# A change to a kernel

A Trainium2 kernel in raw Bass. Each change is traced through the code before it is run; then its result is given, and at the end why.

## The inputs

From the reference program:

~~~python
D_MODEL = 1024
BATCH = 1
SEQ = 512
DEPTH = 2
MEM_LEN = 256
HEAD_DIM = 64
DA_HEADS = 4
DA_V_DIM = 2 * HEAD_DIM
GQ_HEADS = 8
GQ_KV_HEADS = 2
GQ_REP = GQ_HEADS // GQ_KV_HEADS
MX_HEADS = 4
MX_HEAD_DIM = 128
BRANCH_W = 512
N_BRANCHES = 3
GRID_W = 64
ROPE_THETA = 10000.0
Q_BLOCK = 128
NORM_EPS = 1e-6
N_GROUPS = 4
EXPERTS_PER_GROUP = 8
N_EXPERTS = N_GROUPS * EXPERTS_PER_GROUP
TOP_K = 2
D_EXPERT = 512
MOE_BLOCK = 128
IN_WIDTHS = (DA_HEADS * 2 * HEAD_DIM,
             DA_HEADS * 2 * HEAD_DIM,
             DA_HEADS * DA_V_DIM,
             GQ_HEADS * HEAD_DIM,
             GQ_KV_HEADS * HEAD_DIM,
             GQ_KV_HEADS * HEAD_DIM,
             MX_HEADS * MX_HEAD_DIM,
             N_BRANCHES * D_MODEL)
D_IN = sum(IN_WIDTHS)
kernel_name = 'hybrid_diffattn_axialgqa_memxattn_hiermoe'
F32 = jnp.float32
_drawn_inputs = setup_inputs
def setup_inputs(seed: int = 0) -> dict:
    key = jax.random.key(seed)
    ks = jax.random.split(key, 32)
    def nrm(k, shape, scale):
        return jax.random.normal(k, shape, F32) * scale
    def gain(k, shape):
        return 1.0 + 0.02 * jax.random.normal(k, shape, F32)
    D = D_MODEL
    return {
        'x': nrm(ks[0], (BATCH, SEQ, D), 1.0),
        'mem': nrm(ks[1], (BATCH, MEM_LEN, D), 1.0),
        'mem_norm_g': gain(ks[2], (D,)),
        'w_mem_kv': nrm(ks[3], (D, 2 * MX_HEADS * MX_HEAD_DIM), D ** -0.5),
        'norm1_g': gain(ks[4], (DEPTH, D)),
        'w_in': nrm(ks[5], (DEPTH, D, D_IN), D ** -0.5),
        'lam_q1': nrm(ks[6], (DEPTH, HEAD_DIM), 0.1),
        'lam_k1': nrm(ks[7], (DEPTH, HEAD_DIM), 0.1),
        'lam_q2': nrm(ks[8], (DEPTH, HEAD_DIM), 0.1),
        'lam_k2': nrm(ks[9], (DEPTH, HEAD_DIM), 0.1),
        'subln_g': gain(ks[10], (DEPTH, DA_V_DIM)),
        'q_norm_g': gain(ks[11], (DEPTH, HEAD_DIM)),
        'k_norm_g': gain(ks[12], (DEPTH, HEAD_DIM)),
        'w_up_a': nrm(ks[13], (DEPTH, BRANCH_W, D), BRANCH_W ** -0.5),
        'w_up_b': nrm(ks[14], (DEPTH, BRANCH_W, D), BRANCH_W ** -0.5),
        'w_up_c': nrm(ks[15], (DEPTH, BRANCH_W, D), BRANCH_W ** -0.5),
        'w_out': nrm(ks[16], (DEPTH, D, D), D ** -0.5),
        'norm2_g': gain(ks[17], (DEPTH, D)),
        'w_router_group': nrm(ks[18], (DEPTH, D, N_GROUPS), D ** -0.5),
        'b_router_group': nrm(ks[19], (DEPTH, N_GROUPS), 0.01),
        'w_router_expert': nrm(ks[20], (DEPTH, D, N_EXPERTS), D ** -0.5),
        'b_router_expert': nrm(ks[21], (DEPTH, N_EXPERTS), 0.01),
        'w_exp_gate': nrm(ks[22], (DEPTH, N_EXPERTS, D, D_EXPERT), D ** -0.5),
        'w_exp_up': nrm(ks[23], (DEPTH, N_EXPERTS, D, D_EXPERT), D ** -0.5),
        'w_exp_down': nrm(ks[24], (DEPTH, N_EXPERTS, D_EXPERT, D), D_EXPERT ** -0.5),
        'final_norm_g': gain(ks[25], (D,)),
    }
def setup_inputs(seed=0):
    import zlib
    import numpy as np
    out = dict(_drawn_inputs(seed))
    spreads = {}
    factors = {'mem_norm_g': 4.774,
     'q_norm_g': 5.048,
     'k_norm_g': 5.954,
     'b_router_group': 4.12,
     'b_router_expert': 3.202,
     'final_norm_g': 7.845,
     'lam_q2': 4.334,
     'subln_g': 2.837}
    for name, (base, spread) in spreads.items():
        noise = np.random.default_rng([zlib.crc32(name.encode()), seed]).standard_normal(out[name].shape)
        drawn = base * np.exp(spread * noise) if base else spread * noise
        out[name] = __import__('jax').numpy.asarray(drawn.astype(out[name].dtype))
    for name, factor in factors.items():
        out[name] = (out[name] * factor).astype(out[name].dtype)
    return out
~~~

## The kernel

This version passes the check below. Parts that the changes do not touch are left out, as marked.

~~~python
import math
from contextlib import ExitStack
import numpy as np
import concourse.bass as bass
from concourse import mybir
F32 = mybir.dt.float32
F32R = mybir.dt.float32r
I32 = mybir.dt.int32
ALU = mybir.AluOpType
ACT = mybir.ActivationFunctionType
AX = mybir.AxisListType
P = 128
D = 1024
SEQ = 512
DEPTH = 2
MEM = 256
HD = 64
GRID_W = 64
EPS = 1e-6
NG, EPG = 4, 8
NE = NG * EPG
TOPK = 2
FE = 512
KT = D // P
TT = SEQ // P
SLOTS = SEQ * TOPK
CAP = 96
MAXOV = SLOTS // CAP
NSMALL = 13 * DEPTH + 9
QW = 256
NQ = SLOTS // QW
AQ, AK, AV, BQ, BK, BV, CQ, GL = 0, 512, 1024, 1536, 2048, 2176, 2304, 2816
RING = 6
MEM_SLOTS = (5, 4)
DENSE_PANELS = (
    ("in", AQ, 512, "dv", 8), ("in", AK, 512, "dv", 8), ("in", AV, 512, "da", 8),
# ... lines 37 to 43 left out
ND = len(DENSE_PANELS)
PANEL_AT = {n: j for j, n in enumerate(("aq", "ak", "av", "gate0", "", "up0", "bq", "bkv", "gate1", "", "up1",
                                        "cq", "gate2", "", "up2", "out0", "out1")) if n}
PER_DV = sum(n for *_, kind, n in DENSE_PANELS if kind == "dv")
PER_DA = sum(n for *_, kind, n in DENSE_PANELS if kind == "da")
FIRST_DA = 6
UPS_DV = [sum(p[4] for p in DENSE_PANELS[:PANEL_AT[f"up{br}"] + 1] if p[3] == "dv") for br in range(3)]
CW = 256
CHUNKS = [(j, c) for j, p in enumerate(DENSE_PANELS) for c in range(p[2] // CW)]
NC = len(CHUNKS)
def used_after(l, j, c=None):
    kind, n = DENSE_PANELS[j][3:]
    before = sum(p[4] for p in DENSE_PANELS[:j] if p[3] == kind)
    parts = max(DENSE_PANELS[j][2] // CW, 1)
    return kind, (PER_DV * l if kind == "dv" else FIRST_DA + PER_DA * l) + before + n * (parts if c is None else c + 1) // parts
DRING = 2
PARTS_SLOT, LOW_SLOT, GATE_SLOT = 2, 4, 5
EXPERT_SLOTS = ((5, 1, 0), (3, 2, 4))
OVER_SLOTS = (5, 3, 2)
def dense_slot(l, j):
    slot = j % DRING
    return slot, l * len(range(slot, ND, DRING)) + j // DRING + 1
ITEMS = [(br, j, t) for br in range(3) for j in (range(4) if br < 2 else range(2)) for t in range(TT)]
BRANCH_ITEMS = [[n for n, it in enumerate(ITEMS) if it[0] == br] for br in range(3)]
NI = len(ITEMS)
def build(nc, a, out):
    with ExitStack() as ctx:
        return _build(nc, ctx, a, out)
def _build(nc, ctx, a, out):
    def sem(name):
        return ctx.enter_context(nc.semaphore(name))
    def sb(name, shape, dt=F32):
        return ctx.enter_context(nc.sbuf_tensor(name, shape, dt))
    KB = 1024
# ... lines 78 to 82 left out
    ring = [nc.alloc_sbuf_tensor_at(f"ring{i}", [P, 4096], F32, offset=ring_base + i * 16 * KB) for i in range(RING)]
    xres = sb("xres", [P, TT, D])
# ... lines 85 to 95 left out
    gcols = sb("gcols", [P, 2 * DEPTH + 1, KT])
# ... lines 97 to 120 left out
    wts = sb("wts", [P, 2, TT])
    def at(name, shape, kb, dt=F32):
        size = 4 * int(np.prod(shape[1:]))
        assert kb * KB + size <= arena_kb * KB, name
        return nc.alloc_sbuf_tensor_at(name, shape, dt, offset=base + int(kb * KB))
# ... lines 126 to 136 left out
    wH = [nc.alloc_sbuf_tensor_at(f"wH{i}", [P, KT, CW], F32R, offset=ring_base + (PARTS_SLOT + i) * 16 * KB) for i in range(2)]
    wL = [nc.alloc_sbuf_tensor_at(f"wL{i}", [P, KT, CW], F32R, offset=ring_base + ((PARTS_SLOT + i) * 16 + 8) * KB) for i in range(2)]
# ... lines 139 to 162 left out
    gath = at("gath", [P, 2 * TT, D], 16)
# ... lines 164 to 182 left out
    bank = [ctx.enter_context(nc.psum_tensor(f"bank{i}", [P, 512], F32)) for i in range(8)]
    ybuf = nc.dram_tensor("ybuf", [SLOTS + CAP, D], F32, kind="Internal").ap()
    consts_in = sem("consts_in")
    x_in = sem("x_in")
    mem_in = sem("mem_in")
    ident_in = sem("ident_in")
    mem_gain_in = sem("mem_gain_in")
    const_made = sem("const_made")
    mem_w_in = [sem(f"mem_w_in{i}") for i in range(2)]
    loaded = [sem(f"loaded{i}") for i in range(DRING)]
    high_done = sem("high_done")
    split_done = sem("split_done")
    exp_loaded = [sem(f"exp_loaded{i}") for i in range(RING)]
    ss_done = sem("ss_done")
    std_done = sem("std_done")
    xn_ready = sem("xn_ready")
    nt_done = sem("nt_done")
    nt_out = sem("nt_out")
    dv_done = sem("dv_done")
    dv_free = sem("dv_free")
    da_done = sem("da_done")
    da_free = sem("da_free")
# ... lines 205 to 236 left out
    gate_done = sem("gate_done")
    silu_done = sem("silu_done")
    up_done = sem("up_done")
# ... lines 240 to 246 left out
    ov = [{n: sem(f"ov_{n}{l}") for n in ("l0", "l1", "l2", "gate", "silu", "up", "hid", "steps", "high", "split", "down", "yout", "store", "over")}
          for l in range(DEPTH)]
    y_all = sem("y_all")
    gathered = [sem(f"gathered{i}") for i in range(2 * TT)]
    combined = sem("combined")
    fin = sem("fin")
    out_sem = sem("out_sem")
    vs = sem("vs")
    asm = sem("asm")
    lam_d = sem("lam_d")
    lam_e = sem("lam_e")
    fing_in = sem("fing_in")
    fing = at("fing", [P, D], 48)
    yfin = at("yfin", [P, 2, D], 52)
    block = ctx.enter_context(nc.Block())
    def wait(eng, s, n):
        if not isinstance(n, int) or n > 0:
            eng.wait_ge(s, n)
    def used(l, j, c=None):
        kind, n = used_after(l, j, c)
        return (dv_done if kind == "dv" else da_done), n
    def panel_free(l, j):
        if DENSE_PANELS[j][0] == "up":
            return used(l, j)
        return split_done, NC * l + sum(q <= j for q, _ in CHUNKS)
    def slot_free(l, s):
        if s == GATE_SLOT:
            return dv_free, PER_DV * l + UPS_DV[2]
        if s == LOW_SLOT:
            return used(l, ND - 1)
        if s >= PARTS_SLOT:
            return used(l, *CHUNKS[max(n for n in range(NC) if n % 2 == s - PARTS_SLOT)])
        return panel_free(l, max(j for j in range(ND) if j % DRING == s))
    def wide(t, c):
        return t[:, 0:KT * c].rearrange("p (k c) -> p k c", k=KT)
    @block.sync
    def _(sp):
        def col(v, n):
            return v.rearrange("(k p) -> p k", p=P)
        def dense_load(l, j):
            kind, c0, width = DENSE_PANELS[j][:3]
            s, _ = dense_slot(l, j)
            if kind == "in":
                dst, src = wide(ring[s], width), a["w_in"][l, :, c0:c0 + width].rearrange("(k p) c -> p k c", p=P)
            elif kind == "out":
                dst, src = wide(ring[s], width), a["w_out"][l, :, c0:c0 + width].rearrange("(k p) c -> p k c", p=P)
            else:
                w = (a["w_up_a"], a["w_up_b"], a["w_up_c"])[c0]
                dst, src = ring[s][:].rearrange("p (k c) -> p k c", k=4), w[l].rearrange("(k p) c -> p k c", p=P)
            sp.dma_start(dst, src).then_inc(loaded[s], 16)
        sp.dma_start(memx[:], a["mem"].rearrange("b (t p) d -> p (b t) d", p=P)).then_inc(mem_in, 16)
        sp.dma_start(ident[:], a["ident"]).then_inc(ident_in, 16)
        sp.dma_start(gcols[:, 2 * DEPTH, :], col(a["mem_norm_g"], KT), allow_slow_non_contiguous=True).then_inc(mem_gain_in, 16)
        for n in range(2):
            sp.dma_start(wide(ring[MEM_SLOTS[n]], 512), a["w_mem_kv"][:, n * 512:(n + 1) * 512].rearrange(
                "(k p) c -> p k c", p=P)).then_inc(mem_w_in[n], 16)
        dense_load(0, 0)
        sp.dma_start(xres[:], a["x"].rearrange("b (t p) d -> p (b t) d", p=P)).then_inc(x_in, 16)
        small = []
        def load(dst, src):
            small.append(sp.dma_start(dst, src, allow_slow_non_contiguous=True).then_inc(consts_in, 16))
        for l in range(DEPTH):
            load(gcols[:, 2 * l, :], col(a["norm1_g"][l], KT))
# ... lines 310 to 329 left out
        dense_load(0, 1)
        def dense_loads(l, js):
            for j in js:
                if j >= DRING:
                    sp.wait_ge(*panel_free(l, j - DRING))
                else:
                    sp.wait_ge(down_split, 4 * (NE * l - 1))
                dense_load(l, j)
        for l in range(DEPTH):
            dense_loads(l, range(DRING, ND))
            def expert_loads(i):
                for b in range(2):
                    e = 2 * i + b
                    ei = slice(e, e + 1) if isinstance(e, int) else bass.ds(e, 1)
                    for k, w in enumerate((a["w_exp_gate"], a["w_exp_up"], a["w_exp_down"])):
                        s = EXPERT_SLOTS[b][k]
                        if isinstance(i, int):
                            sp.wait_ge(*slot_free(l, s))
                        else:
                            E = NE * l + e - 2
                            sp.wait_ge(*((gate_done, E + 1), (up_done, 2 * E + 2), (down_split, 4 * E + 4))[k])
                        sp.dma_start(ring[s][:].rearrange("p (k c) -> p k c", c=w.shape[3]),
                                     w[l, ei].rearrange("e (k p) c -> p (e k) c", p=P)).then_inc(exp_loaded[s], 16)
            expert_loads(0)
            with sp.Fori(1, NE // 2) as i:
                expert_loads(i)
            if l + 1 < DEPTH:
                dense_loads(l + 1, range(DRING))
            sp.wait_ge(up_done, 2 * NE * (l + 1))
            sp.wait_ge(tab_ready, l + 1)
            nov = sp.value_load(ovn[0:1, 0:1], min_val=0, max_val=MAXOV)
            with sp.If(nov > 0):
                with sp.Fori(0, nov) as i:
                    e = sp.value_load(ove[0:1, bass.ds(i, 1)], min_val=0, max_val=NE - 1)
                    for k, w in enumerate((a["w_exp_gate"], a["w_exp_up"], a["w_exp_down"])):
                        s = OVER_SLOTS[k]
                        o = ov[l]
                        sp.wait_ge(*((o["gate"], i + 1), (o["up"], 2 * i + 2), (o["down"], 4 * i + 4))[k])
                        sp.dma_start(ring[s][:].rearrange("p (k c) -> p k c", c=w.shape[3]),
                                     w[l, bass.ds(e, 1)].rearrange("e (k p) c -> p (e k) c", p=P)
                                     ).then_inc(ov[l][f"l{k}"], 16)
            sp.nop()
        for t in range(TT):
            sp.wait_ge(fin, t + 1)
            sp.dma_start(out[0, t * P:(t + 1) * P, :], yfin[:, t % 2, :]).then_inc(out_sem, 16)
            sp.wait_ge(out_sem, 16 * (t + 1))
    @block.gpsimd
    def _(pool):
        for l in range(DEPTH):
            if l:
                pool.wait_ge(ov[l - 1]["over"], 1)
            for n, (j, ch) in enumerate(CHUNKS):
                if n >= 2:
                    pool.wait_ge(*used(l, *CHUNKS[n - 2]))
                s, count = dense_slot(l, j)
                pool.wait_ge(loaded[s], 16 * count)
                w = wide(ring[s], DENSE_PANELS[j][2])[:, :, ch * CW:(ch + 1) * CW]
                pool.tensor_copy(wH[n % 2][:], w).then_inc(high_done, 1)
                pool.wait_ge(high_done, NC * l + n + 1)
                pool.tensor_tensor(wL[n % 2][:], w, wH[n % 2][:].bitcast(F32), ALU.subtract).then_inc(split_done, 1)
            pool.wait_ge(y_all, l + 1)
            for t in range(TT):
                for j in range(2):
                    pool.indirect_dma_start(
                        out=gath[:, 2 * t + j, :], out_offset=None, in_=ybuf[0:SLOTS, :],
                        in_offset=bass.IndirectOffsetOnAxis(ap=desti[:, j, t:t + 1], axis=0),
                    ).then_inc(gathered[2 * t + j], 16)
        pool.wait_ge(combined, DEPTH * TT)
        pool.dma_start(fing[:], a["final_norm_g"].rearrange("(o d) -> o d", o=1).broadcast_to([P, D])).then_inc(fing_in, 16)
    all_consts = 16 * NSMALL
    norm_tiles = {"mem": 0}
    for l in range(DEPTH):
        norm_tiles["n1", l] = 2 + 8 * l
        norm_tiles["n2", l] = 2 + 8 * l + 4
    norm_tiles["fin"] = 2 + 8 * DEPTH
    @block.tensor
    def _(pe):
        cnt_ = {"dv": 0, "da": 0, "tr": 0, "perm": 0, "chunk": 0}
        def chunk():
            n = cnt_["chunk"]
            cnt_["chunk"] += 1
            pe.wait_ge(split_done, n + 1)
            return wH[n % NC % 2], wL[n % NC % 2]
        def product(dst, lhs, rhs, k):
            (lH, lL), (rH, rL) = lhs, rhs
            pe.matmul(dst, lH, rH, start=(k == 0), stop=False)
            pe.matmul(dst, lH, rL, start=False, stop=False)
            return pe.matmul(dst, lL, rH, start=False, stop=(k == KT - 1))
        def dense(kind, lhs, rhs, n, cols):
            c = cnt_[kind]
            cnt_[kind] += 1
            done, free, b = (dv_done, dv_free, 0) if kind == "dv" else (da_done, da_free, 2)
            wait(pe, free, c - 1)
            for k in range(n):
                mm = pe.matmul(bank[b + c % 2][:, 0:cols], lhs(k), rhs(k), start=(k == 0), stop=(k == n - 1))
            return mm.then_inc(done, 1)
        def split_dense(kind, lhs, rhs, cols):
            c = cnt_[kind]
            cnt_[kind] += 1
            done, free, b = (dv_done, dv_free, 0) if kind == "dv" else (da_done, da_free, 2)
            wait(pe, free, c - 1)
            for k in range(KT):
                mm = product(bank[b + c % 2][:, 0:cols], lhs(k), rhs(k), k)
            mm.then_inc(done, 1)
        def norm_transposes(key, tiles):
            g0 = norm_tiles[key]
            for t in tiles:
                g = g0 + t
                pe.wait_ge(xn_ready, g + 1)
                wait(pe, nt_out, g - 1)
                for k in range(KT):
                    tr = pe.transpose(bank[4 + 2 * (g % 2) + k // 4][:, (k % 4) * P:(k % 4 + 1) * P],
                                      xn[:, g % 2, k * P:(k + 1) * P], ident[:])
                tr.then_inc(nt_done, 1)
        def head_transposes():
            r = cnt_["tr"]
            cnt_["tr"] += 1
            pe.wait_ge(rope_ready, r + 1)
            wait(pe, tr_out, r - 1)
            for k in range(2):
                tr = pe.transpose(bank[4 + r % 2][:, k * P:(k + 1) * P], roped[:, r % 2, k * P:(k + 1) * P], ident[:])
            tr.then_inc(tr_done, 1)
        def by_tokens(kind, chunks, between):
            for ch in range(chunks):
                H, L = chunk()
                for t in range(TT):
                    tok = slice(t * P, (t + 1) * P)
                    split_dense(kind, lambda k: (hH[:, k, tok], hL[:, k, tok]), lambda k: (H[:, k, :], L[:, k, :]), CW)
                    between(TT * ch + t)
        def by_features(groups):
            for f in range(groups):
                if f % 2 == 0:
                    H, L = chunk()
                cols = slice(f % 2 * P, (f % 2 + 1) * P)
                split_dense("da", lambda k: (H[:, k, cols], L[:, k, cols]), lambda k: (hH[:, k, :], hL[:, k, :]), 512)
        def attention(l, br):
# ... lines 466 to 481 left out
            def gate_part(q):
                for x in range(64 // len(items) * q, 64 // len(items) * (q + 1)):
                    f, k = x // KT, x % KT
                    if x % (2 * KT) == 0:
                        gate_w[0] = chunk()
                    if k == 0:
                        wait(pe, da_free, cnt_["da"] - 1)
                    H, L = (w[:, k, f % 2 * P:(f % 2 + 1) * P] for w in gate_w[0])
                    mm = product(bank[2 + cnt_["da"] % 2][:], (H, L), (hH[:, k, :], hL[:, k, :]), k)
                    if k == KT - 1:
                        mm.then_inc(da_done, 1)
                        cnt_["da"] += 1
            def turn(n):
                pe.wait_ge(p_ready, n + 1)
                wait(pe, pt_out, n)
                maps = 1 if br == 0 else 2
                nk = 4 if br < 2 else 2
                for m in range(maps):
                    for k in range(nk):
                        tr = pe.transpose(bank[4 + m][:, k * P:(k + 1) * P], prob[:, 2 * (n % 2) + m, k * P:(k + 1) * P], ident[:])
                tr.then_inc(pt_done, 1)
# ... lines 503 to 529 left out
        def ups(l, br):
            s, count = dense_slot(l, PANEL_AT[f"up{br}"])
            pe.wait_ge(loaded[s], 16 * count)
            up = ring[s][:].rearrange("p (k c) -> p k c", k=4)
            if br == 0:
                pe.wait_ge(sub_out, 4 * (l + 1))
            else:
                pe.wait_ge(o_out, l * NI + BRANCH_ITEMS[br][-1] + 1)
            for f in range(KT):
                dense("dv", lambda k: up[:, k, f * P:(f + 1) * P], lambda k: oT[:, k, :], 4, 512)
# ... lines 540 to 554 left out
        for l in range(DEPTH):
            n1 = norm_tiles["n1", l]
            norm_transposes(("n1", l), range(2))
            pe.wait_ge(nt_out, n1 + 1)
            def after_query(i):
                if i < 2:
                    norm_transposes(("n1", l), [i + 2])
                if i < 3:
                    pe.wait_ge(nt_out, n1 + i + 2)
                for _ in range((0, 0, 1, 2)[i] if i < 4 else 1):
                    head_transposes()
# ... lines 566 to 619 left out
            def expert(i, b):
                E = NE * l + b + 2 * i
                panels = EXPERT_SLOTS[b]
                s0 = pe.value_load(sidx[0:1, bass.ds(2 * i + b, 1)] if not isinstance(i, int) else sidx[0:1, b:b + 1],
                                   min_val=0, max_val=SLOTS)
                wg, wu = (ring[s] for s in panels[:2])
                one_expert(s0, wg, wu, b, [(exp_loaded[s], 16 * (NE // 2 * l + i + 1)) for s in panels[:2]],
                           silu_free=(silu_done, E - 1), hid_free=(hid_done, 2 * (E - 1)), hid_at=(hid_done, 2 * E),
                           y_free=(y_out, 2 * E), split_at=(down_split, 4 * E), done=(gate_done, up_done, down_done))
            def one_expert(s0, wg, wu, b, arrive, silu_free, hid_free, hid_at, y_free, split_at, done):
# ... lines 630 to 646 left out
                for f in range(4):
# ... lines 648 to 650 left out
                    H, L = dH[f % 3], dL[f % 3]
# ... lines 652 to 673 left out
            pe.sem_inc(o["over"], 1)
    @block.scalar
    def _(act):
        c = {"da": 0, "tr": 0}
        made = {}
        def own(s):
            made[s.name] = made.get(s.name, 0) + 1
            act.wait_ge(s, made[s.name])
        def squares(key, nt, src, ready):
            g0 = norm_tiles[key]
            for t in range(nt):
                ready(t)
                act.activation(junk[:], src(t), ACT.Square, accum_out=ss[:, t:t + 1]).then_inc(ss_done, 1)
                own(ss_done)
                act.activation(std[:, t:t + 1], ss[:, t:t + 1], ACT.Sqrt, scale=1.0 / D, bias=eps[:, 0:1]).then_inc(std_done, 1)
                own(std_done)
        def dense_out(dst, cols):
            n = c["da"]
            c["da"] += 1
            act.wait_ge(da_done, n + 1)
            act.activation(dst, bank[2 + n % 2][:, 0:cols], ACT.Copy).then_inc(da_free, 1)
            own(da_free)
        def heads_out(dst, tok):
            n = c["tr"]
            c["tr"] += 1
            act.wait_ge(tr_done, n + 1)
            act.activation(dst[:, :, tok], bank[4 + n % 2][:, 0:2 * P].rearrange("p (b t) -> p b t", b=2),
                           ACT.Copy).then_inc(tr_out, 1)
            own(tr_out)
# ... lines 703 to 719 left out
            def exps(n):
                for m in range(2):
                    act.wait_ge(bias_ready, 2 * n + m + 1)
                    wait(act, pt_done, n - 1)
                    act.activation(prob[:, 2 * (n % 2) + m, 0:cols], bank[m][:, 0:cols], ACT.Exp,
                                   bias=nbias[:, 2 * (n % 2) + m:2 * (n % 2) + m + 1], scale=scale,
                                   accum_out=rowsum[:, 2 * (n % 2) + m:2 * (n % 2) + m + 1]).then_inc(exp_done, 1)
                    own(exp_done)
            def turned(n):
                act.wait_ge(pt_done, n + 1)
                wait(act, pv_done, n)
                for m in range(maps_t):
                    ins = act.activation(pT[:, m, 0:nk, :], bank[4 + m][:, 0:nk * P].rearrange("p (k t) -> p k t", k=nk), ACT.Copy)
                ins.then_inc(pt_out, 1)
                own(pt_out)
# ... lines 735 to 749 left out
            def gate_out(f):
                g = c["da"]
                c["da"] += 1
                act.wait_ge(da_done, g + 1)
                if f == 0:
                    wait(act, dv_free, PER_DV * l + UPS_DV[br - 1] if br else 0)
                act.activation(gates_s[:, f, :], bank[2 + g % 2][:], ACT.Copy).then_inc(da_free, 1)
                own(da_free)
# ... lines 758 to 766 left out
        def sigmoids():
            for f in range(KT):
                act.activation(gates_s[:, f, :], gates_s[:, f, :], ACT.Sigmoid).then_inc(gate_ready, 1)
                own(gate_ready)
        for l in range(DEPTH):
            if l:
                squares(("n1", l), TT, lambda t: xres[:, t, :], lambda t: act.wait_ge(combined, (l - 1) * TT + t + 1))
            def turned_tile(i):
                h = i // TT % 2 * 2
                heads_out((qT if i < 2 * TT else kT)[:, h:h + 2], slice(i % TT * P, (i % TT + 1) * P))
# ... lines 777 to 785 left out
            for h in range(4):
                act.wait_ge(sub_turned, 4 * l + h + 1)
                act.activation(oT[:, h, :], bank[4 + h][:], ACT.Copy, scale=subg[:, l:l + 1]).then_inc(sub_out, 1)
                own(sub_out)
            sigmoids()
# ... lines 791 to 803 left out
            sigmoids()
            squares(("n2", l), TT, lambda t: xres[:, t, :], lambda t: act.wait_ge(dv_free, PER_DV * (l + 1) - TT + t + 1))
            act.wait_ge(nt_out, norm_tiles["n2", l] + TT)
            for t in range(TT):
                act.activation(xnH[:, t, :], xres[:, t, :], ACT.Copy, scale=rstd[:, t:t + 1]).then_inc(xn_high, 1)
                own(xn_high)
            act.wait_ge(gd_ready, 2 * l + 1)
# ... lines 811 to 815 left out
            for q in range(NQ):
                for k in range(KT):
                    g = (NQ * l + q) * KT + k
                    act.wait_ge(perm_done, g + 1)
                    act.activation(hsT[:, k, q * QW:(q + 1) * QW], bank[4 + g % 4][:, 0:QW], ACT.Copy,
                                   scale=gcols[:, 2 * l + 1, k:k + 1]).then_inc(perm_out, 1)
                    own(perm_out)
            act.wait_ge(starts_ready, l + 1)
            def window(b, s0, down_w, arrive, gate_at, hid_at, down_at, high, silu, y, store):
                wd = down_w[:].rearrange("p (k c) -> p k c", k=4)
                def high_part(f):
                    wait(act, down_at[0], down_at[1] + (0, -2, -1, 1)[f])
                    act.activation(dH[f % 3][:], wd[:, f, :], ACT.Copy).then_inc(high, 1)
                act.wait_ge(*arrive)
                for f in range(3):
                    high_part(f)
                act.wait_ge(*gate_at)
                wait(act, *hid_at)
                act.activation(gate_s[:, b], bank[b][:, 0:4 * CAP].rearrange("p (f c) -> p f c", f=4), ACT.Silu).then_inc(silu, 1)
                high_part(3)
                act.wait_ge(down_at[0], down_at[1] + 4)
                wait(act, *store)
                for h in range(2):
                    act.activation(ysb[0:CAP, h * 512:(h + 1) * 512], bank[4 + h][0:CAP, :], ACT.Copy).then_inc(y[0], 1)
                act.wait_ge(y[0], y[1] + 2)
                act.dma_start(ybuf[bass.ds(s0, CAP), :], ysb[0:CAP, :]).then_inc(store[0], 16)
            def expert(i, b):
                E = NE * l + 2 * i + b
                s0 = act.value_load(sidx[0:1, bass.ds(2 * i + b, 1)] if not isinstance(i, int) else sidx[0:1, b:b + 1],
                                    min_val=0, max_val=SLOTS)
                slot = EXPERT_SLOTS[b][2]
                window(b, s0, ring[slot], (exp_loaded[slot], 16 * (NE // 2 * l + i + 1)), (gate_done, E + 1),
                       (hid_done, 2 * (E - 1)), (down_done, 4 * E), down_high, silu_done, (y_out, 2 * E), (y_stored, 16 * E))
# ... lines 849 to 856 left out
            act.sem_inc(o["yout"], 2)
            nov = act.value_load(ovn[0:1, 0:1], min_val=0, max_val=MAXOV)
            with act.If(nov > 0):
                with act.Fori(0, nov) as i:
                    s0 = act.value_load(ovs[0:1, bass.ds(i, 1)], min_val=0, max_val=SLOTS)
                    window(0, s0, ring[OVER_SLOTS[2]], (o["l2"], 16 * i + 16), (o["gate"], i + 2), (o["hid"], 2 * i + 2),
                           (o["down"], 4 * i + 4), o["high"], o["silu"], (o["yout"], 2 * i + 2), (o["store"], 0))
                    act.wait_ge(o["store"], 16 * i + 16)
            act.sem_inc(y_all, 1)
        squares("fin", TT, lambda t: xres[:, t, :], lambda t: act.wait_ge(combined, (DEPTH - 1) * TT + t + 1))
    @block.vector
    def _(dve):
        c = {"dv": 0, "vs": 0, "rope": 0}
        made = {}
        def own(s):
            made[s.name] = made.get(s.name, 0) + 1
            dve.wait_ge(s, made[s.name])
        def v(ins):
            c["vs"] += 1
            ins.then_inc(vs, 1)
            dve.wait_ge(vs, c["vs"])
        def norm(key, nt, src, gcol, dst, ready=lambda t: None, between=lambda t: None):
            g0 = norm_tiles[key]
            def normalise(t):
                g = g0 + t
                ready(t)
                dve.wait_ge(std_done, g + 1)
                v(dve.reciprocal(rstd[:, t:t + 1], std[:, t:t + 1]))
                wait(dve, nt_done, g - 1)
                dve.tensor_scalar(xn[:, g % 2, :], src(t), rstd[:, t:t + 1], None, ALU.mult).then_inc(xn_ready, 1)
                own(xn_ready)
            def columns(t):
                g = g0 + t
                dve.wait_ge(nt_done, g + 1)
                for h in range(2):
                    ins = dve.tensor_tensor(dst[:, 4 * h:4 * h + 4, t * P:(t + 1) * P],
                                            bank[4 + 2 * (g % 2) + h][:].rearrange("p (k t) -> p k t", k=4),
                                            gcol[:, 4 * h:4 * h + 4].unsqueeze(2).broadcast_to([P, 4, P]), ALU.mult)
                ins.then_inc(nt_out, 1)
                own(nt_out)
            def split_columns(t):
                g = g0 + t
                tok = slice(t * P, (t + 1) * P)
                dve.wait_ge(nt_done, g + 1)
                for h in range(2):
                    ins = dve.tensor_tensor(scaledT[:, g % 2, 4 * h:4 * h + 4, :],
                                            bank[4 + 2 * (g % 2) + h][:].rearrange("p (k t) -> p k t", k=4),
                                            gcol[:, 4 * h:4 * h + 4].unsqueeze(2).broadcast_to([P, 4, P]), ALU.mult)
                v(ins)
                v(dve.tensor_copy(hH[:, :, tok], scaledT[:, g % 2]))
                dve.tensor_tensor(hL[:, :, tok], scaledT[:, g % 2], hH[:, :, tok].bitcast(F32),
                                  ALU.subtract).then_inc(nt_out, 1)
                own(nt_out)
            normalise(0)
            for t in range(nt):
                if t + 1 < nt:
                    normalise(t + 1)
                if dst is None:
                    split_columns(t)
                else:
                    columns(t)
                if t >= 2:
                    between(t - 2)
        def take_dense():
            n = c["dv"]
            c["dv"] += 1
            dve.wait_ge(dv_done, n + 1)
            return bank[n % 2]
        def rotate(x, cos, sin, nh, dst, free):
            xv = x.rearrange("p (h a c) -> p h a c", a=2, c=32)
            dv = dst.rearrange("p (h a c) -> p h a c", a=2, c=32)
            tv = tmp[:, 0:nh * HD].rearrange("p (h a c) -> p h a c", a=2, c=32)
            dve.tensor_tensor(dv, xv, cos, ALU.mult)
            dve.tensor_tensor(tv[:, :, 0], xv[:, :, 1], sin[:, 0].unsqueeze(1).broadcast_to([P, nh, 32]), ALU.mult)
            ins = dve.tensor_tensor(tv[:, :, 1], xv[:, :, 0], sin[:, 1].unsqueeze(1).broadcast_to([P, nh, 32]), ALU.mult)
            if free:
                ins.then_inc(dv_free, 1)
                own(dv_free)
            else:
                v(ins)
            return dve.tensor_tensor(dst, dst, tmp[:, 0:nh * HD], ALU.add)
# ... lines 938 to 945 left out
        for l in range(DEPTH):
            lv = lamv[:, 4 * l:4 * l + 4, :].rearrange("p (a b) c -> p a b c", b=2)
            v(dve.tensor_tensor(lv[:, :, 0], lv[:, :, 0], lv[:, :, 1], ALU.mult))
            dve.tensor_reduce(lamd[:, 2 * l:2 * l + 2], lv[:, :, 0], AX.X, ALU.add).then_inc(lam_d, 1)
            own(lam_d)
        def lambdas():
            dve.wait_ge(lam_e, 1)
            for l in range(DEPTH):
                v(dve.tensor_tensor(lam[:, l:l + 1], lamd[:, 2 * l:2 * l + 1], lamd[:, 2 * l + 1:2 * l + 2], ALU.subtract))
                v(dve.tensor_tensor(lam[:, l:l + 1], lam[:, l:l + 1], laminit[:, l, 0:1], ALU.add))
                v(dve.tensor_tensor(subg[:, l:l + 1], subg[:, l:l + 1], laminit[:, l, 1:2], ALU.mult))
        def attention(l, br):
# ... lines 958 to 960 left out
            def maxima(n):
                for m in range(2):
                    q = 2 * (n % 2) + m
                    dve.wait_ge(s_done, 2 * n + m + 1)
                    wait(dve, exp_done, 2 * n + m - 3)
                    v(dve.tensor_reduce(mx[:, q:q + 1], bank[m][:, 0:cols], AX.X, ALU.max))
                    dve.tensor_scalar(nbias[:, q:q + 1], mx[:, q:q + 1], -scale, None, ALU.mult).then_inc(bias_ready, 1)
                    own(bias_ready)
            def normalise(n):
                q = 2 * (n % 2)
                dve.wait_ge(exp_done, 2 * n + 2)
                v(dve.reciprocal(rsum[:, q:q + 2], rowsum[:, q:q + 2]))
                p0, p1 = prob[:, q, 0:cols], prob[:, q + 1, 0:cols]
                if br == 0:
                    v(dve.tensor_scalar(p1, p1, rsum[:, q + 1:q + 2], lam[:, l:l + 1], ALU.mult, ALU.mult))
                    ins = dve.scalar_tensor_tensor(out=p0, in0=p0, scalar=rsum[:, q:q + 1], in1=p1, op0=ALU.mult, op1=ALU.subtract)
                else:
                    dve.tensor_scalar(p0, p0, rsum[:, q:q + 1], None, ALU.mult)
                    ins = dve.tensor_scalar(p1, p1, rsum[:, q + 1:q + 2], None, ALU.mult)
                ins.then_inc(p_ready, 1)
                own(p_ready)
            for n in items:
                maxima(n)
                normalise(n)
        def gates(l, br):
            for f in range(KT):
                b = take_dense()
                dve.wait_ge(gate_ready, 24 * l + 8 * br + f + 1)
                to = mergedT[:, f, :] if br == 0 else tmp[:]
                mf = mergedT[:, f, :]
                dve.tensor_tensor(to, gates_s[:, f, :], b[:], ALU.mult).then_inc(dv_free, 1)
                own(dv_free)
                if br:
                    v(dve.tensor_tensor(mf, mf, tmp[:], ALU.add))
                if br == 2:
                    v(dve.tensor_copy(hH[:, f, :], mf))
                    dve.tensor_tensor(hL[:, f, :], mf, hH[:, f, :].bitcast(F32), ALU.subtract).then_inc(merged, 1)
                    own(merged)
        for l in range(DEPTH):
            def rope_a(i):
                t = i % TT
                b = take_dense()
                r = c["rope"]
                c["rope"] += 1
                wait(dve, tr_done, r - 1)
                rotate(b[:, 0:CW], cosA[:, t].unsqueeze(1).unsqueeze(1).broadcast_to([P, 4, 2, 32]), sinA[:, t], 4,
                       roped[:, r % 2, :], True).then_inc(rope_ready, 1)
                own(rope_ready)
            norm(("n1", l), TT, lambda t: xres[:, t, :], gcols[:, 2 * l, :], None, between=rope_a)
            for i in range(2, 4 * TT):
                rope_a(i)
            if l == 0:
                lambdas()
            attention(l, 0)
            dve.wait_ge(sq_root, l + 1)
            v(dve.reciprocal(hsq[:], hsq[:]))
            for h in range(4):
                oh = o_tok[:, TT * h:TT * h + TT, :]
# ... lines 1019 to 1029 left out
            for i in range(3 * TT):
# ... lines 1031 to 1040 left out
                v(dve.tensor_tensor(tmp[:, 0:w], raw[:, 0:w], raw[:, 0:w], ALU.mult))
                dve.tensor_reduce(hss[:, 0:nh], tmp[:, 0:w].rearrange("p (h c) -> p h c", c=HD), AX.X, ALU.add).then_inc(hss_done, 1)
                own(hss_done)
                dve.wait_ge(hstd_done, 3 * TT * l + i + 1)
# ... lines 1045 to 1062 left out
            def add_out(n, t):
                b = take_dense()
                xs = xres[:, t, n * CW:(n + 1) * CW]
                dve.tensor_tensor(xs, xs, b[:, 0:CW], ALU.add).then_inc(dv_free, 1)
                own(dv_free)
            for n in range(3):
# ... lines 1069 to 1079 left out
            def argmax(vals, width, m, sel, cnd):
                v(dve.tensor_reduce(m, vals, AX.X, ALU.max))
                v(dve.tensor_tensor(cnd, vals, m.unsqueeze(2).broadcast_to([P, TT, width]), ALU.is_equal))
                v(dve.tensor_tensor(cnd, cnd, first[:, 0:width].unsqueeze(1).broadcast_to([P, TT, width]), ALU.mult))
                v(dve.tensor_reduce(ex[:], cnd, AX.X, ALU.max))
                v(dve.tensor_tensor(sel, cnd, ex[:].unsqueeze(2).broadcast_to([P, TT, width]), ALU.is_equal))
            lgg = lg[:, :, 0:NG]
            argmax(lgg, NG, m1[:], gsel[:], gt[:])
            dve.tensor_tensor(gt[:], lgg, m1[:].unsqueeze(2).broadcast_to([P, TT, NG]), ALU.subtract).then_inc(gd_ready, 1)
            own(gd_ready)
            v(dve.tensor_scalar(gsel[:], gsel[:], 1.0, 1e30, ALU.subtract, ALU.mult))
# ... lines 1091 to 1096 left out
            argmax(em[:], NE, m2[:], sel2[:], cand[:])
            dve.tensor_tensor(cand[:], sel1[:], sel2[:], ALU.add).then_inc(sel_ready, 1)
            own(sel_ready)
            dve.wait_ge(gexp_done, 2 * l + 1)
            dve.tensor_tensor(m2[:], m2[:], m1[:], ALU.subtract).then_inc(gd_ready, 1)
            own(gd_ready)
            v(dve.tensor_reduce(gp[:], gt[:], AX.X, ALU.add))
            v(dve.reciprocal(gp[:], gp[:]))
            for t in range(TT):
                dve.wait_ge(xn_high, TT * l + t + 1)
                ins = dve.scalar_tensor_tensor(out=xnL[:, t, :], in0=xres[:, t, :], scalar=rstd[:, t:t + 1],
                                               in1=xnH[:, t, :].bitcast(F32), op0=ALU.mult, op1=ALU.subtract)
            ins.then_inc(split_ready, 1)
            own(split_ready)
            dve.wait_ge(gexp_done, 2 * l + 2)
# ... lines 1112 to 1123 left out
            for q in range(NQ):
# ... lines 1125 to 1130 left out
                for t in range(TT):
                    ins = dve.scalar_tensor_tensor(out=pick[:, q % 2, t, :], in0=iota[:], scalar=desth[:, 1, t:t + 1],
                                                   in1=pick[:, q % 2, t, :].bitcast(F32),
                                                   op0=ALU.is_equal, op1=ALU.add)
                ins.then_inc(pick_ready, 1)
                own(pick_ready)
                if q == 1:
# ... lines 1138 to 1153 left out
            def per_e(x):
                return x.unsqueeze(1).broadcast_to(full)
# ... lines 1156 to 1173 left out
            def window(b, down_w, high_at, split, down_at, silu_at, up_at, hid_sem, made_at):
                wd = down_w[:].rearrange("p (k c) -> p k c", k=4)
                def low_part(f):
                    dve.wait_ge(high_at[0], high_at[1] + f + 1)
                    wait(dve, down_at[0], down_at[1] + (0, -2, -1, 1)[f])
                    dve.tensor_tensor(dL[f % 3][:], wd[:, f, :], dH[f % 3][:].bitcast(F32), ALU.subtract).then_inc(split, 1)
                for f in range(3):
                    low_part(f)
                dve.wait_ge(*silu_at)
                for h in range(2):
                    fs = slice(2 * h, 2 * h + 2)
                    dve.wait_ge(up_at[0], up_at[1] + h + 1)
                    dve.tensor_tensor(gate_s[:, b, fs, :], gate_s[:, b, fs, :],
                                      bank[2 + 4 * b + h][:, 0:2 * CAP].rearrange("p (f c) -> p f c", f=2),
                                      ALU.mult).then_inc(hid_whole, 1)
                    dve.wait_ge(hid_whole, made_at + 2 * h + 1)
                    dve.tensor_copy(hidH[:, b, fs, :], gate_s[:, b, fs, :]).then_inc(hid_whole, 1)
                    dve.wait_ge(hid_whole, made_at + 2 * h + 2)
                    dve.tensor_tensor(hidL[:, b, fs, :], gate_s[:, b, fs, :], hidH[:, b, fs, :].bitcast(F32),
                                      ALU.subtract).then_inc(hid_sem, 1)
                low_part(3)
            def expert(i, b):
                E = NE * l + 2 * i + b
                window(b, ring[EXPERT_SLOTS[b][2]], (down_high, 4 * E), down_split, (down_done, 4 * E),
                       (silu_done, E + 1), (up_done, 2 * E), hid_done, 4 * E)
# ... lines 1199 to 1204 left out
            o = ov[l]
            hid_whole = o["steps"]
            dve.sem_inc(o["hid"], 2)
            nov = dve.value_load(ovn[0:1, 0:1], min_val=0, max_val=MAXOV)
            with dve.If(nov > 0):
                with dve.Fori(0, nov) as i:
                    window(0, ring[OVER_SLOTS[2]], (o["high"], 4 * i), o["split"], (o["down"], 4 * i + 4),
                           (o["silu"], i + 1), (o["up"], 2 * i + 2), o["hid"], 4 * i)
            dve.nop()
            for t in range(TT):
                for j in range(2):
                    dve.wait_ge(gathered[2 * t + j], 16 * (l + 1))
                    ins = dve.scalar_tensor_tensor(out=xres[:, t, :], in0=gath[:, 2 * t + j, :], scalar=wts[:, j, t:t + 1],
                                                   in1=xres[:, t, :], op0=ALU.mult, op1=ALU.add)
                    if j == 0:
                        v(ins)
                ins.then_inc(combined, 1)
                own(combined)
        dve.wait_ge(fing_in, 16)
        for t in range(TT):
            dve.wait_ge(std_done, norm_tiles["fin"] + t + 1)
            v(dve.reciprocal(rstd[:, t:t + 1], std[:, t:t + 1]))
            wait(dve, out_sem, 16 * (t - 1))
            dve.scalar_tensor_tensor(out=yfin[:, t % 2, :], in0=xres[:, t, :], scalar=rstd[:, t:t + 1], in1=fing[:],
                                     op0=ALU.mult, op1=ALU.mult).then_inc(fin, 1)
            own(fin)
_INS = ("x", "mem", "mem_norm_g", "w_mem_kv", "norm1_g", "w_in", "lam_q1", "lam_k1", "lam_q2", "lam_k2",
        "subln_g", "q_norm_g", "k_norm_g", "w_up_a", "w_up_b", "w_up_c", "w_out", "norm2_g",
        "w_router_group", "b_router_group", "w_router_expert", "b_router_expert",
        "w_exp_gate", "w_exp_up", "w_exp_down", "final_norm_g")
# ... lines 1235 to 1252 left out
def kernel(**inputs):
# ... lines 1254 to 1258 left out
    for name, arr in given.items():
        arrays[f"in_{name}"] = arr
        aps[name] = nc.dram_tensor(f"in_{name}", arr.shape, mybir.dt.from_np(arr.dtype), kind="ExternalInput").ap()
    result = nc.dram_tensor("result", (1, SEQ, D), F32, kind="ExternalOutput").ap()
# ... lines 1263 to 1266 left out
~~~

## The check

Each version is built for the chip and then run in the instruction-level simulator with its race detector on. The run must end, and the outputs must be finite and agree with the reference within bounds. A version can fail by a data race, a semaphore race, a deadlock, NaN or inf, wrong values, a read of memory that it has not written, or a refusal by the build. The simulator fills memory that was never written with NaN and refuses most reads of bytes that still belong to an earlier tile.

## Change 1, to the kernel above

~~~diff
--- before.py
+++ after.py
@@ -24,7 +24,7 @@
 KT = D // P
 TT = SEQ // P
 SLOTS = SEQ * TOPK
-CAP = 96
+CAP = 84
 MAXOV = SLOTS // CAP
 NSMALL = 13 * DEPTH + 9
 QW = 256
@@ -192,6 +192,8 @@
     loaded = [sem(f"loaded{i}") for i in range(DRING)]
     high_done = sem("high_done")
     split_done = sem("split_done")
+    first_high = sem("first_high")
+    first_split = sem("first_split")
     exp_loaded = [sem(f"exp_loaded{i}") for i in range(RING)]
     ss_done = sem("ss_done")
     std_done = sem("std_done")
@@ -256,7 +258,7 @@
     lam_d = sem("lam_d")
     lam_e = sem("lam_e")
     fing_in = sem("fing_in")
-    fing = at("fing", [P, D], 48)
+    fing = at("fing", [P, D], 72)
     yfin = at("yfin", [P, 2, D], 52)
     block = ctx.enter_context(nc.Block())
     def wait(eng, s, n):
@@ -265,10 +267,16 @@
     def used(l, j, c=None):
         kind, n = used_after(l, j, c)
         return (dv_done if kind == "dv" else da_done), n
+    def split_at(l, n):
+        return (first_split, 2 * (l - 1) + n + 1) if l and n < 2 else (split_done, NC * l - 2 * l + n + 1)
+    def chunk_of(l, n):
+        j, ch = CHUNKS[n]
+        s, count = dense_slot(l, j)
+        return wide(ring[s], DENSE_PANELS[j][2])[:, :, ch * CW:(ch + 1) * CW], (loaded[s], 16 * count)
     def panel_free(l, j):
         if DENSE_PANELS[j][0] == "up":
             return used(l, j)
-        return split_done, NC * l + sum(q <= j for q, _ in CHUNKS)
+        return split_at(l, sum(q <= j for q, _ in CHUNKS) - 1)
     def slot_free(l, s):
         if s == GATE_SLOT:
             return dv_free, PER_DV * l + UPS_DV[2]
@@ -353,9 +361,6 @@
             expert_loads(0)
             with sp.Fori(1, NE // 2) as i:
                 expert_loads(i)
-            if l + 1 < DEPTH:
-                dense_loads(l + 1, range(DRING))
-            sp.wait_ge(up_done, 2 * NE * (l + 1))
             sp.wait_ge(tab_ready, l + 1)
             nov = sp.value_load(ovn[0:1, 0:1], min_val=0, max_val=MAXOV)
             with sp.If(nov > 0):
@@ -364,11 +369,14 @@
                     for k, w in enumerate((a["w_exp_gate"], a["w_exp_up"], a["w_exp_down"])):
                         s = OVER_SLOTS[k]
                         o = ov[l]
+                        sp.wait_ge(*((gate_done, NE * (l + 1) - 1), (gate_done, NE * (l + 1)), (up_done, 2 * NE * (l + 1)))[k])
                         sp.wait_ge(*((o["gate"], i + 1), (o["up"], 2 * i + 2), (o["down"], 4 * i + 4))[k])
                         sp.dma_start(ring[s][:].rearrange("p (k c) -> p k c", c=w.shape[3]),
                                      w[l, bass.ds(e, 1)].rearrange("e (k p) c -> p (e k) c", p=P)
                                      ).then_inc(ov[l][f"l{k}"], 16)
             sp.nop()
+            if l + 1 < DEPTH:
+                dense_loads(l + 1, range(DRING))
         for t in range(TT):
             sp.wait_ge(fin, t + 1)
             sp.dma_start(out[0, t * P:(t + 1) * P, :], yfin[:, t % 2, :]).then_inc(out_sem, 16)
@@ -376,16 +384,13 @@
     @block.gpsimd
     def _(pool):
         for l in range(DEPTH):
-            if l:
-                pool.wait_ge(ov[l - 1]["over"], 1)
-            for n, (j, ch) in enumerate(CHUNKS):
+            for n in range(2 if l else 0, NC):
                 if n >= 2:
                     pool.wait_ge(*used(l, *CHUNKS[n - 2]))
-                s, count = dense_slot(l, j)
-                pool.wait_ge(loaded[s], 16 * count)
-                w = wide(ring[s], DENSE_PANELS[j][2])[:, :, ch * CW:(ch + 1) * CW]
+                w, arrived = chunk_of(l, n)
+                pool.wait_ge(*arrived)
                 pool.tensor_copy(wH[n % 2][:], w).then_inc(high_done, 1)
-                pool.wait_ge(high_done, NC * l + n + 1)
+                pool.wait_ge(high_done, split_at(l, n)[1])
                 pool.tensor_tensor(wL[n % 2][:], w, wH[n % 2][:].bitcast(F32), ALU.subtract).then_inc(split_done, 1)
             pool.wait_ge(y_all, l + 1)
             for t in range(TT):
@@ -394,7 +399,6 @@
                         out=gath[:, 2 * t + j, :], out_offset=None, in_=ybuf[0:SLOTS, :],
                         in_offset=bass.IndirectOffsetOnAxis(ap=desti[:, j, t:t + 1], axis=0),
                     ).then_inc(gathered[2 * t + j], 16)
-        pool.wait_ge(combined, DEPTH * TT)
         pool.dma_start(fing[:], a["final_norm_g"].rearrange("(o d) -> o d", o=1).broadcast_to([P, D])).then_inc(fing_in, 16)
     all_consts = 16 * NSMALL
     norm_tiles = {"mem": 0}
@@ -408,7 +412,7 @@
         def chunk():
             n = cnt_["chunk"]
             cnt_["chunk"] += 1
-            pe.wait_ge(split_done, n + 1)
+            pe.wait_ge(*split_at(n // NC, n % NC))
             return wH[n % NC % 2], wL[n % NC % 2]
         def product(dst, lhs, rhs, k):
             (lH, lL), (rH, rL) = lhs, rhs
@@ -863,6 +867,12 @@
                            (o["down"], 4 * i + 4), o["high"], o["silu"], (o["yout"], 2 * i + 2), (o["store"], 0))
                     act.wait_ge(o["store"], 16 * i + 16)
             act.sem_inc(y_all, 1)
+            if l + 1 < DEPTH:
+                act.wait_ge(o["over"], 1)
+                for n in range(2):
+                    w, arrived = chunk_of(l + 1, n)
+                    act.wait_ge(*arrived)
+                    act.activation(wH[n][:], w, ACT.Copy).then_inc(first_high, 1)
         squares("fin", TT, lambda t: xres[:, t, :], lambda t: act.wait_ge(combined, (DEPTH - 1) * TT + t + 1))
     @block.vector
     def _(dve):
@@ -1006,7 +1016,8 @@
                 rotate(b[:, 0:CW], cosA[:, t].unsqueeze(1).unsqueeze(1).broadcast_to([P, 4, 2, 32]), sinA[:, t], 4,
                        roped[:, r % 2, :], True).then_inc(rope_ready, 1)
                 own(rope_ready)
-            norm(("n1", l), TT, lambda t: xres[:, t, :], gcols[:, 2 * l, :], None, between=rope_a)
+            norm(("n1", l), TT, lambda t: xres[:, t, :], gcols[:, 2 * l, :], None,
+                 ready=combine_ahead if l else lambda t: None, between=rope_a)
             for i in range(2, 4 * TT):
                 rope_a(i)
             if l == 0:
@@ -1211,7 +1222,12 @@
                     window(0, ring[OVER_SLOTS[2]], (o["high"], 4 * i), o["split"], (o["down"], 4 * i + 4),
                            (o["silu"], i + 1), (o["up"], 2 * i + 2), o["hid"], 4 * i)
             dve.nop()
-            for t in range(TT):
+            if l + 1 < DEPTH:
+                for n in range(2):
+                    w, _ = chunk_of(l + 1, n)
+                    dve.wait_ge(first_high, 2 * l + n + 1)
+                    dve.tensor_tensor(wL[n][:], w, wH[n][:].bitcast(F32), ALU.subtract).then_inc(first_split, 1)
+            def combine(t):
                 for j in range(2):
                     dve.wait_ge(gathered[2 * t + j], 16 * (l + 1))
                     ins = dve.scalar_tensor_tensor(out=xres[:, t, :], in0=gath[:, 2 * t + j, :], scalar=wts[:, j, t:t + 1],
@@ -1220,8 +1236,13 @@
                         v(ins)
                 ins.then_inc(combined, 1)
                 own(combined)
-        dve.wait_ge(fing_in, 16)
+            def combine_ahead(t):
+                for u in ([0, 1], [2], [3], [])[t]:
+                    combine(u)
         for t in range(TT):
+            combine_ahead(t)
+            if t == 0:
+                dve.wait_ge(fing_in, 16)
             dve.wait_ge(std_done, norm_tiles["fin"] + t + 1)
             v(dve.reciprocal(rstd[:, t:t + 1], std[:, t:t + 1]))
             wait(dve, out_sem, 16 * (t - 1))
~~~

### Trace

1. The hunks, in order.
- `CAP` 96 to 84: `MAXOV`, the `ybuf` rows, window widths.
- New semaphores `first_high`, `first_split`.
- `fing` moves from 48 to 72 KB in the arena.
- New `split_at` and `chunk_of`; `panel_free` uses `split_at`.
- SP: the next layer's first two dense loads move behind the overflow loop. One `up_done` wait goes and per-slot waits arrive.
- Pool: chunks 0 and 1 of layer 1 and the `over` wait go. The `combined` wait before the `fing` load goes.
- PE: `chunk` waits on `split_at`.
- ACT: writes `wH[0]`, `wH[1]` for layer 1.
- DVE: writes `wL[0]`, `wL[1]`. The combine loop becomes `combine(t)`, called through `combine_ahead` from the next `norm` or the final loop.

2. `CAP` = 84. `MAXOV` = 1024 // 84 = 12. The gate read is `bank[b][:, 0:4 * CAP]` = 336 fp32, under the 512 of one bank. The up read is 168. `ybuf` has 1108 rows, and a store at `s0` up to 1024 ends at 1108. The printed users follow the constant; `one_expert` is partly left out.

3. `fing` at 72 KB takes 72 to 76. The printed tenants are `gath` at 16 to 48 and `yfin` at 52 to 60. What else lies at 72, and whether `arena_kb` covers 76, is in lines left out, so nothing is concluded. The load is issued after the pool's `y_all` wait of 2 and the last gathers. `fing` at 48 would not have overlapped `gath` either.

4. Do the split counts agree? Layer 0: `split_at(0, n)` is `split_done`, n+1, and the pool increments it NC times. Layer 1, n = 0 and 1: `first_split` 1 and 2. Layer 1, n = 2: NC - 2 + 3 = NC + 1, the pool's first increment of that layer. Last n = NC-1: 2*NC - 2, and NC + (NC - 2) increments exist. `high_done` counts the same way, so `pool.wait_ge(high_done, split_at(l, n)[1])` is met by the copy just before it. These counts match.

5. `panel_free(1, 0)`: panel 0 is 512 wide, two chunks, so `split_at(1, 1)` = `first_split` 2. DVE increments that after reading `ring[0]`, and ACT's read precedes it through `first_high`. The reload of slot 0 with panel 2 is ordered.

6. The SP overflow loads. Slot 5 is the gate of b = 0, last expert 30, so `gate_done` 31 = `NE * (l + 1) - 1`. Slot 3 is the gate of b = 1, expert 31, so 32. Slot 2 is the up of expert 31, so `up_done` 64. Each wait names the last reader. The moved dense loads go to slots 0 and 1, which `OVER_SLOTS` (5, 3, 2) does not touch, and they still wait for `down_split` 124.

7. ACT's new writes. `wH[0]` is in slot 2 and `wH[1]` in slot 3, and overflow weights lived in both. ACT waits `o["over"]` 1 and has itself waited in `window` for the down products of every expert and overflow. The Trainium skill's PSUM page warns that an increment carried by a sequencer instruction does not signal completion of a matmul. Here the waits on `down_done` or `o["down"]` supply completion, and matmuls complete in program order. The operands are SBUF to SBUF, legal for ScalarE. `chunk_of(1, 0)` and `chunk_of(1, 1)` both read `ring[0]`, after `loaded[0]`.

8. DVE's `wL`: at l = 0 it waits `first_high` 1 then 2, matching ACT's two increments. `w` has landed, since ACT waited for it before its copy. Pool chunk 2 rewrites `wH[0]` only after `used(1, *CHUNKS[0])`, which PE reaches after `first_split`. No fault here.

9. The combine. The body is now inside `def combine(t):` and holds `dve.wait_ge(gathered[2 * t + j], 16 * (l + 1))`. Which `l` does it use? `combine` takes only `t`; `l` is the loop variable of the enclosing DVE function, and Python reads it when the call is made. At the end of iteration l = 0 nothing is called; only the functions are defined.

10. Iteration l = 1: `norm(("n1", l), ..., ready=combine_ahead if l else ...)` runs `normalise(0)`, which calls `ready(0)`, so `combine(0)` and `combine(1)`. At that call `l` is 1. The emitted wait is `gathered[0]` ≥ 16 * 2 = 32. The `def` statements at the foot of iteration 1 have not run yet, but even the older function object shares the same variable, so nothing keeps 0.

11. Who raises `gathered[0]` to 32? The pool issues one gather per layer into each semaphore: 16 after `y_all` 1, and 16 more after `y_all` 2. Before the second, the pool in layer 1 waits at n = 2 for `used(1, *CHUNKS[0])`, which is `dv_done` from PE's layer 1 products. It also waits for `y_all` 2, raised by ACT after layer 1's experts.

12. Can PE get there? Its layer 1 starts with `norm_transposes(("n1", l), range(2))`, whose first wait is `xn_ready` ≥ g + 1 with g = 10. DVE raises that only in `normalise(0)`, after `ready(0)` returns. ACT's `squares(("n1", 1), ...)` waits for `combined` ≥ 1, which also comes only from `combine(0)`. So DVE waits for the pool, the pool for PE, and PE and ACT for DVE. SP stops too, on later panels.

13. The other calls: in the final loop `l` is still 1, so the wait of 32 would be right for layer 1's gathers. Had the first calls used l = 0, the order `[0, 1], [2], [3], []` would supply `combined` t + 1 before each `std_done` wait. Only the layer 1 call is wrong.

14. Weighing. The cycle of steps 10 to 12 is certain on every schedule and independent of the data: `gathered[0]` stands at 16 against a wait of 32. What could come first is a refusal over the arena limit for `fing`, which rests on unseen lines. The new split handoff and overflow waits, which run earlier, are ordered. The forecast is that the run stops at the start of layer 1 with all engines waiting.

Verdict before the run: it deadlocks (chance of passing: 3 in 100).

### Result

The version deadlocked.

~~~text
DeadlockException: Deadlock detected!
simulate(): machine quiescent with 10 timeline(s) still parked — deadlock:
  Core 0: DVE waits for PL, PL waits for PE, PE waits for DVE.
  The program has branches, so an instruction said to be still to come may never run.
  Core 0: DVE is stuck at I-14267 (TensorScalarPtr, kernel.py:1233): gathered0 (Sem200) is 16 and must be >= 32. PL I-770 (DMACopy, kernel.py:398) would add 16, but comes 76 instructions after I-643, where PL is stuck.
  Core 0: PL is stuck at I-643 (EventSemaphore, just before kernel.py:392): dv_done (Sem125) is 68 and must be >= 72. PE I-5272 (Matmult, kernel.py:421) would add 1, but comes 42 instructions after I-5227, where PE is stuck; 67 more instructions would add to it.
  Core 0: PE is stuck at I-5227 (EventSemaphore, just before kernel.py:445): xn_ready (Sem122) is 10 and must be >= 11. DVE I-14282 (TensorScalarPtr, kernel.py:896) would add 1, but comes 10 instructions after I-14267, where DVE is stuck; 7 more instructions would add to it.
  Core 0: ACT is stuck at I-10977 (Activation, kernel.py:690): combined (Sem208) is 0 and must be >= 1. DVE I-14270 (TensorScalarPtr, kernel.py:1233) would
~~~

## Trying a fix

Steps 9 to 12 found it: `combine` reads the loop's `l` late, so layer 1's call emits `gathered[0]` >= 32 against 16. PL then parks at `dv_done` 68 of 72, PE at `xn_ready` 10 of 11, and ACT, its line cut off, at `combined` 0 of 1.

~~~diff
--- before.py
+++ after.py
@@ -1228,5 +1228,5 @@
                     dve.wait_ge(first_high, 2 * l + n + 1)
                     dve.tensor_tensor(wL[n][:], w, wH[n][:].bitcast(F32), ALU.subtract).then_inc(first_split, 1)
-            def combine(t):
+            def combine(t, l=l):
                 for j in range(2):
                     dve.wait_ge(gathered[2 * t + j], 16 * (l + 1))
~~~

The default stores the layer when `combine` is defined. Layer 1's norm still calls layer 0's function and waits for 16, already supplied; the final loop calls layer 1's and waits for 32. `combined` again leads each square. What the deadlock hid remains a risk: arena tenants in left-out lines that might overlap `gath` while `combine(3)` is pending, and the `fing` load at 72 without its old wait. The printed orders hold, so a pass is likely. Chance of passing: 85 in 100.

The patched version failed with a data race.

~~~text
RaceCondition: Single-core race (core 0)
WRITE(junk_80) without proper synchronization with prior op WRITE(fing_112) that updates fing_in to 16, but this WRITE only waited on fing_in >= 0. The prior op is SDMA packets on SWDGE queue 0 (qPoolDynamic) engines 0,1,2,3,4,5,6,7,8,9,10,11,12,13,14,15 (#16 on engine 0).
Prior Instruction I-792 :  PL DMACopy out=[dt.float32@fing_112_set:[[1024, 128], [1, 1024]]] in=[dt.float32@in_final_norm_g_set:[[0, 128], [1, 1024]]] queue=qPoolDynamic mode=Copy oob_is_err=True cce_op=AluOpType.bypass single_packet=False ant_dge_precooked=False  update:S[fing_in]+=16
Current Instruction I-12331 : ACT Activation wait:S[combined]>=5 out=[dt.float32@junk_80_set:[[1024, 128], [1, 1024]], dt.float32@ss_set:[[4, 128], [1, 1]]] in=[dt.float32@xres_set:[[4096, 128], [1, 1024]], 0, 1, 0] func=ActivationFunctionType.Square  update:S[ss_done]++1
~~~

### A second try, on top of the first

The first fault is gone: the run now reaches the final `squares`, and a second fault it hid shows. ACT's Square writes `junk` after `combined` >= 5, while PL's load of `fing` may still be writing; ACT has waited for no `fing_in`. Both tensors hold 1024 fp32 per partition. The placement of `junk` is left out, but the race implies that it overlaps 72 to 76 KB, where the change moved `fing`. Ordering the load first would be no cure, since the square would then overwrite the gain before DVE reads it. `fing` needs bytes apart from `junk`, `gath` (16 to 48) and `yfin` (52 to 60). Its former 48 to 52 fits, and there the original ran beside the same squares. Undoing this line keeps the early load; loading after the squares would clash with DVE's wait at `t == 0`, before tiles 2 and 3 are combined.

~~~diff
--- before.py
+++ after.py
@@ -259,5 +259,5 @@
     lam_e = sem("lam_e")
     fing_in = sem("fing_in")
-    fing = at("fing", [P, D], 72)
+    fing = at("fing", [P, D], 48)
     yfin = at("yfin", [P, 2, D], 52)
     block = ctx.enter_context(nc.Block())
~~~

At 48 the gain touches neither `gath` nor `yfin`, and the passing version shows no clash with `junk`. The load now lacks the `combined` wait, so a tenant of 48 to 52 still in use after `y_all` 2 would race. That is unlikely: ACT raises it after the last down products, which follow the expert operands' readers, and the pending combines read `gath`, `wts` and `xres`. The left-out placements keep some doubt. Chance of passing: 84 in 100.

The patched version passed the check.

The run confirms that the stored layer removes the deadlock and that `fing` at 48 clears the race with `junk`. It does not show where left-out tenants lie, and the patched version was not run on a chip. Both edits cure their faults and add no wait. Only the new offset is given up; the combines ahead, the split handoff and the early `fing` load stay. The printed code shows no other late-read `l` to mend.

## Why change 1 failed

Python reads a captured loop variable when the function is called, not when it is defined; this is a rule of Python, not of the chip. In the passing kernel the combine ran inside its own layer's iteration, so `l` was the right layer. The default `l=l` restores that.

The second rule is that two tensors placed by offset on the same bytes may not be live together. `fing` is live from its load to DVE's last product, and ACT's final squares write `junk` within that span. In the passing kernel `fing` lay at 48 to 52 KB. The `combined` wait alone would not have protected 72: a square may start on the same `combined` count, and nothing orders it against the load.

A chip would hang as well (not run): the cycle is in the program's waits, and the Trainium skill's page on debugging hangs names unsatisfiable semaphore waits as a usual cause.

The trace in hindsight. Step 10 decided the first failure, with steps 11 and 12 closing the cycle. The result settled the doubt in step 14 that a build refusal over `fing` might come first, since the run reached the simulator. Step 3 left open what else lies at 72 KB. The first try's run answered that: `junk` does, and the patched version puts `fing` back at 48. The final squares were printed, but the place of `junk` was not, so the trace could not have fixed the overlap from the shown lines. The split handoff and overflow waits of steps 4 to 8 stand unchanged in the patched version, which passed. That SP stops too (step 12) is not named in the printed part of the message.

To carry over. When a loop body is moved into a nested function that a later iteration calls, check which value of each captured loop variable the call sees, and recount every semaphore threshold built from it. When a tensor is moved in a shared arena, check every tenant of the new bytes over its whole life, from load to last read.
